# A change to a kernel

A Trainium2 kernel in Tile. Each change is traced through the code before it is run; then its result is given, and at the end why.

## The inputs

From the reference program:

~~~python
D_MODEL = 1024
BATCH = 1
SEQ = 512
DEPTH = 2
N_EVEN = (DEPTH + 1) // 2
N_ODD = DEPTH // 2
RET_HEADS = 4
RET_DK = 128
RET_DV = 256
RET_CHUNK = 128
ROPE_BASE = 10000.0
RET_QK = RET_HEADS * RET_DK
RET_V = RET_HEADS * RET_DV
SSM_HEADS = 16
SSM_HEADDIM = 64
SSM_DINNER = SSM_HEADS * SSM_HEADDIM
SSM_STATE = 128
SSM_GROUPS = 2
SSM_CONV = 4
SSM_CHUNK = 128
SSM_XBC = SSM_DINNER + 2 * SSM_GROUPS * SSM_STATE
EVEN_SPLITS = [RET_QK, RET_QK, RET_V, RET_V, SSM_DINNER, SSM_XBC, SSM_HEADS]
EVEN_IN = sum(EVEN_SPLITS)
EVEN_MIX = RET_V + SSM_DINNER
CONF_DIM = D_MODEL // 2
CONF_KERNEL = 31
S5_DIM = D_MODEL // 2
S5_GROUP = 16
S5_GROUPS = S5_DIM // S5_GROUP
S5_STATE = 64
ODD_IN = 2 * CONF_DIM + S5_DIM
ODD_MIX = CONF_DIM + S5_DIM
D_FF = 2816
FFN_CONV = 3
EPS = 1e-6
kernel_name = "hybrid_retention_ssd_conformer_s5_trunk"
F32 = jnp.float32
_first_inputs = setup_inputs
_narrow_inputs = setup_inputs
~~~

The reference program's inputs, by name, type and shape:

~~~text
x: float32 [1, 512, 1024]
mix_norm: float32 [2, 1024]
e_w_in: float32 [1, 1024, 5648]
e_conv_w: float32 [1, 4, 1536]
e_conv_b: float32 [1, 1536]
e_dt_bias: float32 [1, 16]
e_a_log: float32 [1, 16]
e_d: float32 [1, 16]
e_ssm_norm: float32 [1, 1024]
e_w_out: float32 [1, 2048, 1024]
o_w_in: float32 [1, 1024, 1536]
o_dw_w: float32 [1, 31, 512]
o_dw_b: float32 [1, 512]
o_ln_g: float32 [1, 512]
o_ln_b: float32 [1, 512]
o_a_re: float32 [1, 32, 64]
o_a_im: float32 [1, 32, 64]
o_b_re: float32 [1, 32, 64, 16]
o_b_im: float32 [1, 32, 64, 16]
o_c_re: float32 [1, 32, 16, 64]
o_c_im: float32 [1, 32, 16, 64]
o_d: float32 [1, 512]
o_log_step: float32 [1, 32]
o_glu_w: float32 [1, 512, 512]
o_w_out: float32 [1, 1024, 1024]
ffn_norm: float32 [2, 1024]
ffn_w_up: float32 [2, 1024, 5632]
ffn_dw_w: float32 [2, 3, 5632]
ffn_dw_b: float32 [2, 5632]
ffn_w_down: float32 [2, 2816, 1024]
final_norm: float32 [1024]
~~~

## The kernel

This version passes the check below. Parts that the changes do not touch are left out, as marked.

~~~python
import math
from contextlib import nullcontext
import numpy as np
import concourse.bass as bass
import concourse.tile as tile
from concourse import mybir
F32 = mybir.dt.float32
F32R = mybir.dt.float32r
I32 = mybir.dt.int32
AF = mybir.ActivationFunctionType
ALU = mybir.AluOpType
P = 128
T = 512
NT = T // P
D = 1024
KC = D // P
DFF = 2816
NFF = DFF // P
EPS = 1e-6
RH = 4
SH = 16
NPAIR = SH // 2
POOLTAPS = {0: range(1, 31)}
PECONV = (2, 3)
# ... lines 25 to 30 left out
class Trunk:
    def __init__(self, ctx, tc, ins):
# ... lines 33 to 35 left out
        pool = lambda name, bufs, **kw: ctx.enter_context(tc.tile_pool(name=name, bufs=bufs, **kw))
# ... lines 37 to 48 left out
        self.onec = self.const.tile([P, 1], F32, name="onec")
        nc.vector.memset(self.onec, 1.0)
        nc.scalar.activation(self.small("warm", [P, 1], 1), self.onec, AF.Square)
        self.x = [self.xp.tile([P, T], F32, name=f"x{c}") for c in range(KC)]
    def unpack(self, name, items, eng):
        t = self.const.tile([P, sum(n for _, n in items)], F32, name=name)
        eng.dma_start(t, self.ins[name])
        at = 0
        for k, n in items:
            self.c[k] = t[:, at:at + n]
            at += n
    def pp(self, name):
        return self.psum.tile([P, T], F32, name=name, tag="pp", bufs=4)
    def ps(self, name):
        return self.psum.tile([P, T], F32, name=name, tag="ps", bufs=4)
    def tmp(self, name, n=T, dt=F32):
        return self.tp.tile([P, n], dt, name=name, tag="tmp", bufs=6)
    def slot(self, name, dt=F32):
        return self.sl.tile([P, T], dt, name=name, tag="slot", bufs=56)
    def small(self, name, shape, bufs=2, dt=F32):
        return self.sm.tile(shape, dt, name=name, tag=name, bufs=bufs)
    def wload(self, ap, n, eng=None):
        nc = self.nc
        raw = self.wp.tile([P, 1024], F32, name="wraw", tag="wraw", bufs=4)
        hi = self.wp.tile([P, 1024], F32R, name="whi", tag="whi", bufs=3)
        lo = self.wp.tile([P, 1024], F32R, name="wlo", tag="wlo", bufs=3)
        nc.sync.dma_start(raw[:, :n], ap)
        nc.scalar.copy(hi[:, :n], raw[:, :n])
        (eng or nc.vector).tensor_tensor(lo[:, :n], raw[:, :n], hi[:, :n].bitcast(F32), op=ALU.subtract)
        return hi, lo
    def split(self, src, hi, lo):
        self.nc.scalar.copy(hi, src)
        return self.nc.vector.tensor_tensor(lo, src, hi.bitcast(F32), op=ALU.subtract)
    def mm3(self, out, w, x, start, stop):
        mm = self.nc.tensor.matmul
        mm(out, lhsT=w[0], rhs=x[0], start=start, stop=False)
        mm(out, lhsT=w[0], rhs=x[1], start=False, stop=False)
        self.mark = mm(out, lhsT=w[1], rhs=x[0], start=False, stop=stop)
    def proj(self, out, ap, xs, start=True, stop=True, w=None, eng=None):
        nk = len(xs)
        hi, lo = w or self.wload(ap, nk * P, eng)
        for k in range(nk):
            s = slice(k * P, (k + 1) * P)
            self.mm3(out, (hi[:, s], lo[:, s]), xs[k], start and k == 0, stop and k == nk - 1)
    def rsqrt(self, v, shape, name):
        nc = self.nc
        y = self.small(name + "_y", shape)
        b = self.small(name + "_b", shape)
        i = self.small(name + "_i", shape, dt=I32)
        nc.vector.tensor_scalar(i, v.bitcast(I32), 1, None, op0=ALU.arith_shift_right)
        nc.vector.tensor_scalar(y.bitcast(I32), i, -1.0, float(0x5F3759DF), op0=ALU.mult, op1=ALU.add)
        for _ in range(3):
            nc.vector.tensor_tensor(b, y, y, op=ALU.mult)
            nc.vector.scalar_tensor_tensor(b, b, -0.5, v, op0=ALU.mult, op1=ALU.mult)
            nc.vector.scalar_tensor_tensor(y, b, 1.5, y, op0=ALU.add, op1=ALU.mult)
        return y
    def stat_add(self, st, src):
        nc = self.nc
        if "acc" not in st:
            st["acc"] = self.tmp("acc")
            nc.scalar.activation(st["acc"], src, AF.Square)
        else:
            sq = self.tmp("sq")
            nc.scalar.activation(sq, src, AF.Square)
            nc.vector.tensor_tensor(st["acc"], st["acc"], sq, op=ALU.add)
    def rstd_cols(self, acc, n, name):
        nc = self.nc
        p = self.ps("pstat")
        for t in range(NT):
            nc.tensor.matmul(p[:, t:t + 1], lhsT=acc[:, t * P:(t + 1) * P], rhs=self.onec, start=True, stop=True)
        v = self.small(name + "_v", [P, NT])
        nc.vector.tensor_scalar(v, p[:, :NT], 1.0 / n, EPS, op0=ALU.mult, op1=ALU.add)
        return self.rsqrt(v, [P, NT], name)
    def rows(self, col):
        nc = self.nc
        p = self.ps("prow")
        for t in range(NT):
            nc.tensor.transpose(p[:, t * P:(t + 1) * P], col[:, t:t + 1].to_broadcast([P, P]), self.ident)
        r = self.tp.tile([P, T], F32, name="R", tag="R", bufs=2)
        nc.vector.tensor_copy(r, p)
        return r
    def norm_begin(self, gname):
        return dict(g=self.c["g_" + gname], h=[None] * KC)
    def norm_chunk(self, st, c, stat=True):
        nc = self.nc
        x = self.x[c]
        hi = self.slot("xh", F32R)
        lo = self.slot("xl", F32R)
        g = st["g"][:, c:c + 1]
        nc.scalar.activation(hi, x, AF.Copy, scale=g)
        nc.vector.scalar_tensor_tensor(lo, x, g, hi.bitcast(F32), op0=ALU.mult, op1=ALU.subtract)
        st["h"][c] = (hi, lo)
        if stat:
            self.stat_add(st, x)
    def norm_end(self, st):
        st["col"] = self.rstd_cols(st["acc"], D, "rs")
        st["R"] = self.rows(st["col"])
    def ffn(self, l, st, nxt, aside=None, out=None):
# ... lines 147 to 174 left out
        nst = self.norm_begin(nxt)
        spans = [slice(k, min(k + 8, NFF)) for k in range(0, NFF, 8)]
        wdn = lambda c, s: ins[f"wdn{l}"][c, :, s.start * P:s.stop * P]
        for c in range(KC if out is None else KC - 1):
            p = self.pp("pdn")
# ... lines 180 to 184 left out
            else:
                self.stat_add(nst, self.x[c])
                self.gain(nst, c, slice(0, T))
        if out is None:
            return nst
        c = KC - 1
        w = [self.wload(wdn(c, s), (s.stop - s.start) * P) for s in spans]
        HT = T // 2
        for t in range(2):
            ts = slice(t * HT, (t + 1) * HT)
            p = self.pp("pdn")[:, :HT]
            for i, s in enumerate(spans):
# ... lines 197 to 202 left out
    def gain(self, st, c, ts):
        self.nc.gpsimd.tensor_scalar(self.x[c][:, ts], self.x[c][:, ts], st["g"][:, c:c + 1], 1.0, op0=ALU.mult,
                                     op1=ALU.mult)
    def finish(self, st, half, out):
        nc = self.nc
        ts = slice(half * T // 2, (half + 1) * T // 2)
        last = self.tmp("sq")[:, :T // 2]
        nc.scalar.activation(last, self.x[KC - 1][:, ts], AF.Square)
        self.gain(st, KC - 1, ts)
        if half == 0:
            st["p"] = self.ps("pstat")
            for t in range(NT):
                nc.tensor.matmul(st["p"][:, t:t + 1], lhsT=st["acc"][:, t * P:(t + 1) * P], rhs=self.onec, start=True,
                                 stop=True)
        p = st["p"][:, 2 * half:]
        for t in range(2):
            mark = nc.tensor.matmul(p[:, NT + t:NT + t + 1], lhsT=last[:, t * P:(t + 1) * P], rhs=self.onec, start=True,
                                    stop=True)
        v = self.small("fin_v", [P, 2])
        nc.vector.tensor_scalar(v, p[:, :2], 1.0 / D, EPS, op0=ALU.mult, op1=ALU.add)
        nc.vector.scalar_tensor_tensor(v, p[:, NT:NT + 2], 1.0 / D, v, op0=ALU.mult, op1=ALU.add)
        rs = self.rsqrt(v, [P, 2], "fin")
        for t in range(2):
            row = slice((2 * half + t) * P, (2 * half + t + 1) * P)
            for i in range(2):
                p = self.ps("pfin") if i else self.pp("pfin")
                with self.tc.issue_after(mark.ins):
                    for c in range(4):
# ... lines 231 to 237 left out
    def load_params(self):
        self.unpack("c2", PACK2, self.nc.gpsimd)
        self.dw = [self.c[f"dw{l}"].rearrange("p (j k) -> p j k", k=3) for l in range(2)]
        self.db = [self.c[f"db{l}"] for l in range(2)]
    def load_x(self):
# ... lines 243 to 245 left out
        for c in range(KC):
            nc.sync.dma_start(self.x[c], self.ins["xT"][c])
            self.norm_chunk(st, c, False)
            if c in WV0:
                n = min([k for k in (*WV0, KC) if k > c]) - c
# ... lines 251 to 256 left out
    def even(self, st):
        nc = self.nc
        ins = self.ins
        C = self.c
        tri, cb, dtb, alog, dsk, snw = [C[k] for k in ("tri", "cb", "dtb", "alog", "dsk", "snw")]
        cw = C["cw"].rearrange("p (j k) -> p j k", k=4)
        ones = self.const.tile([P, P], F32, name="ones")
        nc.vector.memset(ones, 1.0)
        xs = st["h"]
        def cproj(j, w=None):
            p = self.pp("pxbc")
            self.proj(p, ins["wxbc"][j], xs, w=w)
            return p
        mm = nc.tensor.matmul
        pv = [self.ps("pv0") for _ in range(NT)]
        for k in range(KC):
            hi, lo = st["w"][k]
            for t in range(NT):
                xh, xl = [x[:, t * P:(t + 1) * P] for x in xs[k]]
                o = pv[t][:, :272]
                mm(o, lhsT=xh, rhs=hi, start=k == 0, stop=False)
                mm(o, lhsT=xh, rhs=lo, start=False, stop=False)
                mm(o, lhsT=xl, rhs=hi, start=False, stop=k == KC - 1)
        CH = [P, NT, SH]
        sm = lambda n: self.small(n, CH, bufs=1)
        xd, e, z, z2, q, dt, dA, acs, dec, cdl = [sm("dt" + str(i)) for i in range(10)]
        v0 = [(self.slot("vh", F32R), self.slot("vl", F32R)) for _ in range(2)]
        for t in range(NT):
            self.split(pv[t][:, :256], *[v[:, 256 * (t % 2):256 * (t % 2) + 256] for v in v0[t // 2]])
            nc.scalar.copy(xd[:, t, :], pv[t][:, 256:272])
        first = [cproj(8), cproj(10)]
        for c in range(KC):
            self.stat_add(st, self.x[c])
        self.norm_end(st)
        R, col = st["R"], st["col"]
        bc = lambda t: t.unsqueeze(1).to_broadcast(CH)
        for t in range(NT):
            nc.vector.scalar_tensor_tensor(xd[:, t, :], xd[:, t, :], col[:, t:t + 1], dtb, op0=ALU.mult, op1=ALU.add)
# ... lines 295 to 306 left out
        ea = self.const.tile([P, SH], F32, name="ea")
        nc.scalar.activation(ea, alog, AF.Exp)
        nc.vector.scalar_tensor_tensor(dA, dt, -1.0, bc(ea), op0=ALU.mult, op1=ALU.mult)
        flat = lambda t: t.rearrange("p c h -> p (c h)")
        p = self.ps("pacs")
        nc.tensor.matmul(p[:, 0:64], lhsT=tri, rhs=flat(dA), start=True, stop=True)
        nc.tensor.matmul(p[:, 64:128], lhsT=ones, rhs=flat(dA), start=True, stop=True)
        nc.vector.tensor_copy(flat(acs), p[:, 0:64])
        nc.vector.tensor_tensor(flat(dec), p[:, 64:128], flat(acs), op=ALU.subtract)
        nc.scalar.activation(dec, dec, AF.Exp)
        nc.scalar.activation(flat(cdl), p[:, 64:128], AF.Exp)
        p = self.ps("pacsT")
        for c in range(NT):
            nc.tensor.matmul(p[:SH, c * P:(c + 1) * P], lhsT=dA[:, c, :], rhs=tri, start=True, stop=True)
        acsT = self.tmp("acsT")
        nc.scalar.copy(acsT[:SH], p[:SH])
        acd = self.dram.tile([SH, T], F32, name="acd")
        self.dma_mark = nc.gpsimd.dma_start(acd, acsT[:SH])
# ... lines 325 to 339 left out
        def group(g):
            pre = first if g == 0 else [None, None]
            Bt, Ct[g] = conv(8 + g, "BT", pre[0]), conv(10 + g, "CT", pre[1])
            p = self.ps("pcb")
            for c in range(NT):
                s = slice(c * P, (c + 1) * P)
                nc.tensor.matmul(p[:, s], lhsT=Bt[:, s], rhs=Ct[g][:, s], start=True, stop=True)
            m = self.slot("cbm")
            nc.vector.tensor_tensor(m.rearrange("p (c i) -> p c i", i=P), p.rearrange("p (c i) -> p c i", i=P),
                                    tri.unsqueeze(1).to_broadcast([P, NT, P]), op=ALU.mult)
            cbm[g] = m
            p = self.ps("pBk")
            for c in range(NT - 1):
                s = slice(c * P, (c + 1) * P)
                nc.tensor.transpose(p[:, s], Bt[:, s], self.ident)
            b = self.slot("Bk")
            nc.scalar.copy(b[:, :384], p[:, :384])
            Bk[g] = b
        mix = [None] * 16
        def pair(pr, grp):
# ... lines 360 to 369 left out
            E = self.slot("E")
# ... lines 371 to 373 left out
            for h in range(2):
                for c in range(NT):
                    s = slice(c * P, (c + 1) * P)
                    nc.vector.tensor_scalar(ar[h][:, s], ar[h][:, s], acs[:, c, 2 * pr + h:2 * pr + h + 1], 0.0,
                                            op0=ALU.subtract, op1=ALU.min)
                nc.scalar.activation(ar[h], ar[h], AF.Exp)
                nc.vector.tensor_tensor(ar[h], ar[h], cbm[g], op=ALU.mult)
            p = self.ps("pX")
            for c in range(NT):
                s = slice(c * P, (c + 1) * P)
                nc.tensor.transpose(p[:, s], xc[:, s], self.ident)
            X = self.slot("X")
            v4 = lambda t: t.rearrange("p (c h q) -> p c h q", h=2, q=64)
            hb = lambda t, n: t[:, :n, 2 * pr:2 * pr + 2].unsqueeze(3).to_broadcast([P, n, 2, 64])
            nc.vector.tensor_tensor(v4(X), v4(p), hb(dt, NT), op=ALU.mult)
            XD = self.slot("XD")
            nc.vector.tensor_tensor(v4(XD[:, :384]), v4(X[:, :384]), hb(dec, NT - 1), op=ALU.mult)
            p = self.ps("pst")
            for c in range(NT - 1):
                s = slice(c * P, (c + 1) * P)
                nc.tensor.matmul(p[:, s], lhsT=Bk[g][:, s], rhs=XD[:, s], start=True, stop=True)
            pv = self.slot("prev")
            nc.scalar.copy(pv[:, 0:P], p[:, 0:P])
            for c in range(1, NT - 1):
                for h in range(2):
                    a0, a1 = (c - 1) * P + h * 64, c * P + h * 64
                    nc.vector.scalar_tensor_tensor(pv[:, a1:a1 + 64], pv[:, a0:a0 + 64],
                                                   cdl[:, c, 2 * pr + h:2 * pr + h + 1], p[:, a1:a1 + 64],
                                                   op0=ALU.mult, op1=ALU.add)
            po = self.ps("pyo")
            for c in range(1, NT):
                s = slice(c * P, (c + 1) * P)
                nc.tensor.matmul(po[:, s], lhsT=pv[:, (c - 1) * P:c * P], rhs=Ct[g][:, s], start=True, stop=True)
            pd = self.ps("pyd")
            for h in range(2):
                for c in range(NT):
                    s = slice(c * P, (c + 1) * P)
                    nc.tensor.matmul(pd[64 * h:64 * h + 64, s], lhsT=X[:, c * P + 64 * h:c * P + 64 * h + 64],
                                     rhs=ar[h][:, s], start=True, stop=True)
            y = self.slot("y")
            nc.vector.scalar_tensor_tensor(y, xc, dsk[:, pr:pr + 1], pd, op0=ALU.mult, op1=ALU.add)
# ... lines 415 to 419 left out
        def group_norm(g, grp, ys):
            Rg = self.rows(self.rstd_cols(grp["acc"], 512, "gn"))
            for i in range(4):
                pr = 4 * g + i
                y = ys[i]
                nc.vector.scalar_tensor_tensor(y, y, snw[:, pr:pr + 1], Rg, op0=ALU.mult, op1=ALU.mult)
                hi, lo = self.slot("mh", F32R), self.slot("ml", F32R)
                self.split(y, hi, lo)
                mix[8 + pr] = (hi, lo)
# ... lines 429 to 434 left out
        def rot(ap, name):
            p = self.pp("pqk")
            self.proj(p, ap, xs)
            o = self.slot(name)
            t2 = self.tmp("rot")
            nc.scalar.copy(t2[0:64], p[64:128])
            nc.scalar.copy(t2[64:128], p[0:64])
            nc.vector.tensor_tensor(o, p, cosR, op=ALU.mult)
            nc.vector.tensor_tensor(t2, t2, sinR, op=ALU.mult)
            nc.vector.tensor_tensor(o, o, t2, op=ALU.add)
            return o
        def values(h):
            pv = [self.pp("pv") for _ in range(2)]
            wv = [self.wload(ins["wv"][h - 1, half], 1024) for half in range(2)]
            for t in range(NT):
                o = pv[t // 2][:, 256 * (t % 2):256 * (t % 2) + 256]
                ts = slice(t * P, (t + 1) * P)
                for kc in range(KC):
                    hi, lo = wv[kc // 4]
                    s = slice((kc % 4) * 256, (kc % 4) * 256 + 256)
                    mm(o, lhsT=xs[kc][0][:, ts], rhs=hi[:, s], start=kc == 0, stop=False)
                    mm(o, lhsT=xs[kc][0][:, ts], rhs=lo[:, s], start=False, stop=False)
                    mm(o, lhsT=xs[kc][1][:, ts], rhs=hi[:, s], start=False, stop=kc == KC - 1)
            v = [(self.slot("vh", F32R), self.slot("vl", F32R)) for _ in range(2)]
            for i in range(2):
                self.split(pv[i], *v[i])
            return v
        def head(h):
# ... lines 463 to 467 left out
            for a in range(NT):
                n = T - a * P
                p = self.ps("psc")
                nc.tensor.matmul(p[:, :n], lhsT=k[:, a * P:(a + 1) * P], rhs=q[:, a * P:], start=True, stop=True)
                s = self.tmp("sT")
                nc.vector.scalar_tensor_tensor(s[:, :n], p[:, :n], col[:, a:a + 1], tab[:, :n], op0=ALU.mult,
# ... lines 474 to 479 left out
            for f in range(2):
# ... lines 481 to 485 left out
                gs.append(g)
            py = [self.ps("py") for _ in range(2)]
            bs = self.small("bs", [P, NT, 6])
            mv = self.small("mv", [P, NT, 2])
# ... lines 490 to 502 left out
            for b in range(NT):
                s = slice(256 * (b % 2), 256 * (b % 2) + 256)
                nc.scalar.activation(yn[b // 2][:, s], py[b // 2][:, s], AF.Identity, scale=rs[:, b:b + 1],
                                     bias=nm[:, b:b + 1])
            for f in range(2):
                p = self.ps("pyT")
                for b in range(NT):
                    c0 = 256 * (b % 2) + f * P
# ... lines 511 to 515 left out
        def outp(k0, c, last=None):
            p = self.pp("po")
            self.proj(p, ins["weo"][c, :, k0 * P:(k0 + 4) * P], mix[k0:k0 + 4])
            add = nc.vector.tensor_tensor(self.x[c], self.x[c], p, op=ALU.add)
            if last is not None:
                self.norm_chunk(last, c)
            return add
# ... lines 523 to 526 left out
        def run(*prs):
            for pr in prs:
                ys[pr // 4].append(pair(pr, grp[pr // 4]))
        def outs(k0, half, last=None):
            for c in range(4 * half, 4 * half + 4):
                self.add_mark = outp(k0, c, last)
# ... lines 533 to 556 left out
    def s5_prep(self):
# ... lines 558 to 563 left out
        def sm(shape=S16):
            n_[0] += 1
            return self.s5p.tile(shape, F32, name=f"s5_{n_[0]}")
        def ld(name, shape):
            t = sm(shape)
            nc.gpsimd.dma_start(t, ins[name])
            return t
        with self.tc.issue_after(self.dma_mark.ins), self.tc.issue_after(self.add_mark.ins):
            lr, li, ls = ld("s5ar", S16), ld("s5ai", S16), ld("s5ls", S16)
            half = lambda: [t for s_ in [self.slot("s5m")] for t in
                            (s_[:, :256].rearrange("p (a c) -> p a c", c=16),
                             s_[:, 256:].rearrange("p (a c) -> p a c", c=16))]
            (br, bi), (cr, ci), (bbr, bbi), (bt, nci) = half(), half(), half(), half()
            for t_, n in ((br, "s5br"), (bi, "s5bi"), (cr, "s5cr"), (ci, "s5ci")):
                nc.gpsimd.dma_start(t_, ins[n])
            step, x, th, k, m1, m8, s, c, si, co = [sm() for _ in range(10)]
            magic = 12582912.0
            t, t2_, xc, kk = [sm() for _ in range(4)]
            ki = self.s5p.tile(S16, I32, name="s5ki")
# ... lines 583 to 595 left out
            dv = nc.vector.tensor_tensor
            pexp(step, ls)
            dv(x, lr, step, op=ALU.mult)
            pexp(m1, x)
            dv(m8, m1, m1, op=ALU.mult)
            dv(m8, m8, m8, op=ALU.mult)
            dv(m8, m8, m8, op=ALU.mult)
            dv(th, li, step, op=ALU.mult)
            nc.vector.tensor_scalar(k, th, 1.0 / (2 * math.pi), magic, op0=ALU.mult, op1=ALU.add)
            nc.vector.tensor_scalar(k, k, -magic, None, op0=ALU.add)
# ... lines 606 to 628 left out
            dv(t, e, li, op=ALU.mult)
            dv(fi, fi, t, op=ALU.subtract)
            dv(fi, fi, den, op=ALU.mult)
            nc.vector.tensor_scalar(nci, ci, -1.0, None, op0=ALU.mult)
# ... lines 633 to 639 left out
            def cmul(o_r, o_i, ar, ai, xr, xi, t):
                tt(o_r, ar, xr, op=ALU.mult)
                tt(t, ai, xi, op=ALU.mult)
                tt(o_r, o_r, t, op=ALU.subtract)
                tt(o_i, ar, xi, op=ALU.mult)
                tt(t, ai, xr, op=ALU.mult)
                tt(o_i, o_i, t, op=ALU.add)
            eng.memset(pr[:, :, 0], 1.0)
            eng.memset(pi[:, :, 0], 0.0)
            for m in (1, 2, 4):
                b = lambda t: t[:, :, m:m + 1].to_broadcast([P, 16, m])
                d, r = slice(m + 1, 2 * m + 1), slice(1, m + 1)
                cmul(pr[:, :, d], pi[:, :, d], pr[:, :, r], pi[:, :, r], b(pr), b(pi), pt[:, :, 0:m])
            S256 = [P, 16, 16]
            b = lambda t: t.unsqueeze(2).to_broadcast(S256)
            cmul(bbr, bbi, b(fr), b(fi), br, bi, bt)
            pw2_ = self.slot("s5p2")
# ... lines 657 to 662 left out
            self.w1d = self.dram.tile([2, 4, P, T], F32, name="w1d")
            self.w2d = self.dram.tile([2, 64, 8, T], F32, name="w2d")
            self.tpd = self.dram.tile([P, 8, 8, 64], F32, name="tpd")
            self.rotd = self.dram.tile([3, 2, P, T], F32, name="rotd")
# ... lines 667 to 680 left out
        W = {}
        def rot(h):
            a, b_, c_, d_ = [self.slot(n) for n in ("rotc", "rots", "rott", "rho")]
            v = lambda t: t.rearrange("p (a k) -> p a k", k=64)
            hs = slice(8 * h, 8 * h + 8)
            eng.memset(v(a)[:, :, 0], 1.0)
            eng.memset(v(b_)[:, :, 0], 0.0)
            for n in range(6):
                m = 1 << n
                bc = lambda t: t[:, hs].unsqueeze(2).to_broadcast([P, 8, m])
                d, r = slice(m, 2 * m), slice(0, m)
                cmul(v(a)[:, :, d], v(b_)[:, :, d], v(a)[:, :, r], v(b_)[:, :, r], bc(rots[n][0]), bc(rots[n][1]),
                     v(c_)[:, :, r])
# ... lines 694 to 697 left out
        def weights(q):
            qs = slice(4 * q, 4 * q + 4)
            sh = [P, 4, 8, 16]
            v = lambda t: t.rearrange("p (a j c) -> p a j c", a=4, j=8)
            pw = lambda t: t[:, qs, :].unsqueeze(3).to_broadcast(sh)
            mt = lambda t: t[:, qs, :].unsqueeze(2).to_broadcast(sh)
            w1r, w1i, w2r, w2i, t1, t2 = [self.slot(n) for n in ("w1r", "w1i", "w2r", "w2i", "s5t", "s5u")]
            cmul(v(w1r), v(w1i), pw(qr), pw(qi), mt(bbr), mt(bbi), v(t1))
            V = nc.vector.tensor_tensor
            V(v(w2r), pw(wr), mt(cr), op=ALU.mult)
            V(v(t2), pw(wi), mt(nci), op=ALU.mult)
            V(w2r, w2r, t2, op=ALU.add)
            V(v(w2i), pw(wr), mt(nci), op=ALU.mult)
            V(v(t2), pw(wi), mt(cr), op=ALU.mult)
            V(w2i, w2i, t2, op=ALU.subtract)
            W[q] = (w1r, w1i, w2r, w2i, t1, t2)
        def store(q):
            w1r, w1i, w2r, w2i, t1, t2 = W.pop(q)
            for ri, w in enumerate((w2r, w2i)):
                for g2 in range(2):
                    dma(self.w2d[ri].rearrange("n b (a g x) -> n (b a) g x", a=2, g=2)[:, 4 * q:4 * q + 4, g2, :],
                        w[64 * g2:64 * g2 + 64].rearrange("n (a x) -> n a x", a=4))
            for ri, (w, o) in enumerate(((w1r, t1), (w1i, t2))):
                p = self.ps("pw1")
                for i in range(4):
                    s = slice(i * P, (i + 1) * P)
                    nc.tensor.transpose(p[:, s], w[:, s], self.ident)
                nc.scalar.copy(o, p)
                dma(self.w1d[ri, q], o)
            p = self.ps("pG")
            for a in range(4):
                o = p[:, a * 32:a * 32 + 32]
                c = slice((4 * q + a) * 32, (4 * q + a) * 32 + 32)
                nc.tensor.matmul(o, lhsT=w1r[:, a * P:(a + 1) * P], rhs=cdr[:, c], start=True, stop=False)
                nc.tensor.matmul(o, lhsT=w1i[:, a * P:(a + 1) * P], rhs=cdi[:, c], start=False, stop=True)
            nc.vector.tensor_tensor(gt[:, q * P:(q + 1) * P], gt[:, q * P:(q + 1) * P], p[:, :P], op=ALU.add)
        def toep():
            for i in range(8):
                n = P - 16 * i
                dma(self.tpd[0:n, :, i, :], gt[16 * i:, :].rearrange("p (b x) -> p b x", b=8))
                if i:
                    dma(self.tpd[n:, :, i, :], zt[n:, :].rearrange("p (b x) -> p b x", b=8))
        nop = lambda q: None
        for f, q in ((weights, 0), (weights, 1), (nop, 0), (store, 0), (weights, 2), (store, 1), (weights, 3), (store, 2),
                     (rot, 0), (store, 3), (rot, 1), (nop, 0)):
            f(q)
            yield
        toep()
    def odd(self, st):
        nc = self.nc
        ins = self.ins
        xs = st["h"]
        kb, lg, lb = [self.c[k] for k in ("kb", "lg", "lb")]
        kw = self.c["kw"].rearrange("p (i k) -> p i k", k=31)
        mm = nc.tensor.matmul
        V = nc.vector.tensor_tensor
        cin, cv = [None] * 4, [None] * 4
        def glu_in(i):
            pa = self.pp("pca")
            self.proj(pa, ins["wca"][i], xs)
            pg = self.pp("pcg")
            self.proj(pg, ins["wcg"][i], xs)
            if "R" not in st:
                self.norm_end(st)
            R = st["R"]
            if i in PECONV:
                a = self.tmp("ca")
            else:
                a = self.tp.tile([P, T], F32, name="cp", tag="cp", bufs=2) if i in POOLTAPS else self.slot("ca")
            b = self.tmp("cg")
            V(a, pa, R, op=ALU.mult)
            V(b, pg, R, op=ALU.mult)
            nc.scalar.activation(b, b, AF.Sigmoid)
            if i in PECONV:
                x2 = [self.slot("cx") for _ in range(2)]
                for g in range(2):
                    own, oth = slice(64 * g, 64 * g + 64), slice(64 - 64 * g, 128 - 64 * g)
                    V(x2[g][own], a[own], b[own], op=ALU.mult)
                    nc.vector.memset(x2[g][oth, 0:1], 0.0)
                    nc.scalar.copy(x2[g][oth, 1:], x2[g][own, :T - 1])
                cin[i] = x2
                return
            V(a, a, b, op=ALU.mult)
            cin[i] = a
            o = self.slot(f"cv{i}")
            nc.scalar.activation(o, a, AF.Identity, scale=kw[:, i, 30:31], bias=kb[:, i:i + 1])
            cv[i] = o
            pa = o
            if i in POOLTAPS and len(POOLTAPS[i]) < 30:
                pa = self.slot("cvp")
                nc.gpsimd.memset(pa, 0.0)
            for s in POOLTAPS.get(i, ()):
                t = self.tp.tile([P, T], F32, name="prod", tag="prod", bufs=1)
                nc.gpsimd.tensor_scalar(t, a, kw[:, i, 30 - s:31 - s], 1.0, op0=ALU.mult, op1=ALU.mult)
                nc.gpsimd.tensor_tensor(pa[:, s:], pa[:, s:], t[:, :T - s], op=ALU.add)
            cvp[i] = pa
        cvp = {}
        def conv(i, shifts=range(1, 31), after=None):
            a = cv[i]
            shifts = [s for s in shifts if s not in POOLTAPS.get(i, ())]
            for n, s in enumerate(shifts):
                with self.tc.issue_after(after.ins) if after and not n else nullcontext():
                    nc.vector.scalar_tensor_tensor(a[:, s:], cin[i][:, :T - s], kw[:, i, 30 - s:31 - s], a[:, s:],
                                                   op0=ALU.mult, op1=ALU.add)
        def conv_loads(i):
            for h in range(4):
                t = self.slot("kd")
                ld(t, ins["kd"][PECONV.index(i), :, h * T:(h + 1) * T])
                kd.setdefault(i, []).append(t)
        def conv_pe(i):
            p = self.ps("pcv")
            for j in range(16):
                s = 2 * j
                for g in range(2):
                    w = kd[i][j // 4][:, (j % 4) * P + 64 * g:(j % 4) * P + 64 * g + 64]
                    mm(p[64 * g:64 * g + 64, s:], lhsT=w, rhs=cin[i][g][:, :T - s], start=j == 0, stop=j == 15)
            cv[i] = cvp[i] = self.slot(f"cv{i}")
            nc.scalar.activation(cv[i], p, AF.Identity, bias=kb[:, i:i + 1])
        us, sst, kd = {}, {}, {}
        def s5_state(q):
            p = self.pp("pu")
            self.proj(p, ins["wu"][q], xs)
            if "R" not in st:
                self.norm_end(st)
            uf = self.slot("uf")
            V(uf, p, st["R"], op=ALU.mult)
            u2 = [self.slot("u2")[:64].rearrange("p (g x) -> p g x", g=4) for _ in range(2)]
            for b in range(2):
                p = self.ps("pu2")
                for j in range(4):
                    nc.tensor.transpose(p[:64, j * P:(j + 1) * P], uf[:, 4 * b + j::8], self.ident)
                for e in range(2):
                    nc.scalar.copy(u2[e].rearrange("p g (j c) -> p j g c", c=16)[:, 4 * b:4 * b + 4],
                                   p[:64].rearrange("p (j g c) -> p j g c", j=4, g=8)[:, :, 4 * e:4 * e + 4])
            p = self.ps("puT")
            for g in range(8):
                nc.tensor.transpose(p[:, g * 64:g * 64 + 64], u2[g // 4][:, g % 4, :], self.ident[:64, :64])
            u = self.slot("us")
            nc.scalar.copy(u, p)
            us[q] = u
            w1, rot = s5w[q]
            co, si, rho = rot[:, 0, :], rot[:, 1, :], s5rho[q // 2][:, 256 * (q % 2):256 * (q % 2) + 256]
            p = self.ps("pS")
            for ri in range(2):
                for g in range(8):
                    a = 256 * ri + 64 * (g // 2)
                    mm(p[64 * (g % 2):64 * (g % 2) + 64, a:a + 64], lhsT=w1[ri][:, g * 64:g * 64 + 64],
                       rhs=u[:, g * 64:g * 64 + 64], start=True, stop=True)
            pr, pi = p[:, :256], p[:, 256:]
            t = [self.tmp("s5rot", 256) for _ in range(4)]
            V(t[0], pr, co, op=ALU.mult)
            V(t[1], pi, si, op=ALU.mult)
            V(t[0], t[0], t[1], op=ALU.add)
            V(t[2], pi, co, op=ALU.mult)
            V(t[3], pr, si, op=ALU.mult)
            V(t[2], t[2], t[3], op=ALU.subtract)
            nc.vector.tensor_tensor_scan(t[1], rho, t[0], 0.0, op0=ALU.mult, op1=ALU.add)
            nc.vector.tensor_tensor_scan(t[3], rho, t[2], 0.0, op0=ALU.mult, op1=ALU.add)
            t0, t2 = t[0], t[2]
            t4, t5 = self.tmp("s5rot", 256), self.tmp("s5rot", 256)
            V(t0, t[1], co, op=ALU.mult)
            V(t2, t[3], si, op=ALU.mult)
            V(t4, t[3], co, op=ALU.mult)
            V(t5, t[1], si, op=ALU.mult)
            s_ = self.slot("sst")
            sv = s_.rearrange("p (a g k) -> p a g k", a=4, g=2)
            nc.vector.memset(sv[:, :, :, 0], 0.0)
            kv = lambda x, g2: x[64 * g2:64 * g2 + 64].rearrange("p (a k) -> p a k", k=64)[:, :, :63]
            for g2 in range(2):
                V(sv[0:64, :, g2, 1:], kv(t0, g2), kv(t2, g2), op=ALU.subtract)
                V(sv[64:128, :, g2, 1:], kv(t4, g2), kv(t5, g2), op=ALU.add)
            sst[q] = s_
        ss = [None] * 4
        def s5_y(q):
            y2 = [self.slot("y2")[:64].rearrange("p (i x) -> p i x", i=4) for _ in range(2)]
            p = self.ps("pY")
            for gl in range(4):
                for step in range(2):
                    for b in range(2):
                        tp_, w2 = outw[q][b]
                        g = 4 * b + gl
                        ks = slice(g * 64, g * 64 + 64)
                        o = p[64 * b:64 * b + 64, gl * P:(gl + 1) * P]
                        if step == 0:
                            mm(o, lhsT=us[q][:, ks],
                               rhs=tp_.rearrange("p (i g c) -> p i g c", i=8, g=4)[:, :, gl, :], start=True, stop=False)
                        else:
                            mm(o, lhsT=sst[q][:, ks], rhs=w2[:, gl * P:(gl + 1) * P], start=False, stop=True)
            for b in range(2):
                for e in range(2):
                    nc.scalar.copy(y2[e].rearrange("p i (g c) -> p g i c", c=16)[:, 4 * b:4 * b + 4],
                                   p[64 * b:64 * b + 64].rearrange("p (g i c) -> p g i c", g=4, i=8)[:, :, 4 * e:4 * e + 4])
            return y2
        def s5_gelu(q, y2):
            p = self.ps("pyT")
            for i in range(8):
                nc.tensor.transpose(p[:, i * 64:i * 64 + 64], y2[(7 - i) // 4][:, (7 - i) % 4, :], self.ident[:64, :64])
            s_ = self.slot("sg")
            nc.scalar.activation(s_.rearrange("p (k i) -> p i k", i=8), p.rearrange("p (i k) -> p i k", i=8),
                                 AF.Gelu_apprx_tanh)
            ss[q] = s_
        ld = nc.sync.dma_start
        s5w, s5rho, outw, y2 = {}, {}, {}, {}
        sx, ev = [None] * 4, [None] * 4
        def s5_loads(q):
            w1 = [self.slot("w1") for _ in range(2)]
            for ri in range(2):
                ld(w1[ri], self.w1d[ri, q])
            rot = self.slot("rot").rearrange("p (r x) -> p r x", r=2)
            ld(rot, self.rotd[0:2, q // 2, :, 256 * (q % 2):256 * (q % 2) + 256].rearrange("r p x -> p r x"))
            s5w[q] = (w1, rot)
            if q % 2 == 0:
                rho = self.slot("rho")
                ld(rho, self.rotd[2, q // 2])
                s5rho[q // 2] = rho
        def out_loads(r):
            outw[r] = []
            for b in range(2):
                tp_, w2 = self.slot("toep"), self.slot("w2")
                ld(tp_, self.tpd[:, 2 * r + b].rearrange("p i x -> p (i x)"))
                ld(w2, self.w2d[:, :, 2 * r + b, :].rearrange("r n x -> (r n) x"))
                outw[r].append((tp_, w2))
        def s5_split(q):
            s5_gelu(q, y2[q])
            hi, lo = self.slot("sh", F32R), self.slot("slo", F32R)
            ev[q] = self.split(ss[q], hi, lo)
            sx[q] = (hi, lo)
        glu_in(0)
        s5_loads(0)
        s5_loads(1)
        s5_state(0)
        glu_in(1)
        s5_state(1)
        s5_loads(2)
        s5_loads(3)
        s5_state(2)
        s5_state(3)
        for i in PECONV:
            conv_loads(i)
        glu_in(2)
        for q in range(4):
            out_loads(q)
        glu_in(3)
        conv_pe(2)
        y2[0] = s5_y(0)
        for q in range(1, 4):
            y2[q] = s5_y(q)
            s5_split(q - 1)
        s5_split(3)
        conv_pe(3)
        conv(1)
        mix = [None] * 8
        for m in range(4):
            p = self.pp("pgl")
            self.proj(p, ins["wgl"][m], sx)
            t = self.tmp("sgm")
            sig = nc.scalar.activation(t, p, AF.Sigmoid)
            V(t, t, ss[m], op=ALU.mult)
            hi, lo = self.slot("mh", F32R), self.slot("ml", F32R)
            ev.append(self.split(t, hi, lo))
            mix[4 + m] = (hi, lo)
        def out_s5(cs):
            for c in cs:
                p = self.pp("po")
                self.proj(p, ins["woo"][c, :, 4 * P:], mix[4:])
                V(self.x[c], self.x[c], p, op=ALU.add)
        out_s5(range(2))
        bs, mv = self.small("bs4", [P, NT, 4, 6], 1), self.small("mv", [P, NT, 2])
        pt = [self.ps("pLN") for _ in range(NT)]
        with self.tc.issue_after(self.mark.ins):
            for i in (2, 3, 0, 1):
                for t in range(NT):
                    s = slice(i * P, (i + 1) * P)
                    nc.tensor.transpose(pt[t][:, s], cv[i][:, t * P:(t + 1) * P], self.ident)
                    nc.vector.bn_stats(bs[:, t, i, :], pt[t][:, s])
        for t in range(NT):
            nc.vector.bn_aggr(mv[:, t, :], bs[:, t])
        with self.tc.issue_after(sig.ins):
            nc.scalar.activation(self.small("warm", [P, 1], 1), self.onec, AF.Silu)
        ve = self.small("ve", [P, NT])
        nc.vector.tensor_scalar(ve, mv[:, :, 1], EPS, None, op0=ALU.add)
        rs = self.rsqrt(ve, [P, NT], "gr")
        nm = self.small("nm", [P, NT])
        nc.vector.scalar_tensor_tensor(nm, mv[:, :, 0], -1.0, rs, op0=ALU.mult, op1=ALU.mult)
        zs = []
        for t in range(NT):
            z = self.slot("ln")
            if t % 2 == 0:
                nc.scalar.activation(z, pt[t], AF.Identity, scale=rs[:, t:t + 1], bias=nm[:, t:t + 1])
            else:
                nc.vector.tensor_scalar(z, pt[t], rs[:, t:t + 1], nm[:, t:t + 1], op0=ALU.mult, op1=ALU.add)
            zs.append(z)
        out_s5(range(2, KC))
        for i in range(4):
            p = self.ps("pLNT")
            for t in range(NT):
                nc.tensor.transpose(p[:, t * P:(t + 1) * P], zs[t][:, i * P:(i + 1) * P], self.ident)
            z = self.tmp("lnc")
            nc.scalar.activation(z, p, AF.Silu, scale=lg[:, i:i + 1], bias=lb[:, i:i + 1])
            hi, lo = self.slot("mh", F32R), self.slot("ml", F32R)
            self.split(z, hi, lo)
            mix[i] = (hi, lo)
        nst = self.norm_begin("ffn1")
        for c in range(KC):
            p = self.pp("po")
            self.proj(p, ins["woo"][c, :, :4 * P], mix[:4])
            nc.vector.tensor_tensor(self.x[c], self.x[c], p, op=ALU.add)
            self.norm_chunk(nst, c)
        return nst
def wtiles(w):
    k, m = w.shape
    return w.reshape(k // P, P, m // P, P).transpose(2, 1, 0, 3).reshape(m // P, P, k)
def chunks(v):
    return np.moveaxis(v.reshape(-1, P, *v.shape[1:]), 1, 0)
def tables():
    i = np.arange(P)
    ident = np.eye(P, dtype=np.float32)
    tri = (i[:, None] <= i[None, :]).astype(np.float32)
    inv = np.float32(10000.0) ** (-np.arange(0, P, 2, dtype=np.float32) / np.float32(P))
    ang = (np.arange(T, dtype=np.float32)[None, :] * inv.astype(np.float32)[:, None]).astype(np.float64)
    cos = np.concatenate([np.cos(ang), np.cos(ang)]).astype(np.float32)
    sin = np.concatenate([-np.sin(ang), np.sin(ang)]).astype(np.float32)
    logg = np.log1p(-(2.0 ** (-5.0 - np.arange(RH))))
    diff = np.arange(T)[None, :] - i[:, None]
    ret = np.where(diff >= 0, np.exp(np.maximum(diff, 0) * logg[:, None, None]) * P ** -0.5, 0.0).astype(np.float32)
    return dict(ident=ident, tri=tri, cosT=cos, sinT=sin, ret=ret)
def layout(i):
    n = {k: np.asarray(v) for k, v in i.items()}
    o = tables()
    o["xT"] = n["x"][0].T.reshape(KC, P, T)
    c = {"ident": o.pop("ident"), "tri": o.pop("tri")}
    for name, v in (("mix0", n["mix_norm"][0]), ("ffn0", n["ffn_norm"][0]), ("mix1", n["mix_norm"][1]),
                    ("ffn1", n["ffn_norm"][1]), ("final", n["final_norm"])):
        c["g_" + name] = chunks(v)
    for l in range(2):
        o[f"wup{l}"] = wtiles(n["ffn_w_up"][l])
        o[f"wdn{l}"] = wtiles(n["ffn_w_down"][l])
        c[f"dw{l}"] = chunks(n["ffn_dw_w"][l].T)
        c[f"db{l}"] = chunks(n["ffn_dw_b"][l])
    w = n["e_w_in"][0]
    o["wq"], o["wk"] = wtiles(w[:, 0:512]), wtiles(w[:, 512:1024])
    o["wv"] = w[:, 1024:2048].reshape(2, 4, P, RH, 256).transpose(3, 0, 2, 1, 4)[1:].reshape(RH - 1, 2, P, 1024)
    o["wg"], o["wz"], o["wxbc"] = wtiles(w[:, 2048:3072]), wtiles(w[:, 3072:4096]), wtiles(w[:, 4096:5632])
    o["wv0"] = np.concatenate([w[:, 1024:1280].reshape(KC, P, 256), w[:, 5632:].reshape(KC, P, SH)],
                              axis=2).transpose(1, 0, 2).reshape(P, KC * 272)
    c["cw"], c["cb"] = chunks(n["e_conv_w"][0].T), chunks(n["e_conv_b"][0])
    c["dtb"] = np.tile(n["e_dt_bias"][0][None], (P, 1))
    c["alog"] = np.tile(n["e_a_log"][0][None], (P, 1))
# ... lines 1046 to 1060 left out
    c["lg"], c["lb"] = chunks(n["o_ln_g"][0]), chunks(n["o_ln_b"][0])
    gn = lambda v: np.moveaxis(v.reshape(16, P, *v.shape[2:]), 1, 0)
    o["s5ar"], o["s5ai"] = gn(n["o_a_re"][0]), gn(n["o_a_im"][0])
    o["s5ls"] = gn(np.repeat(n["o_log_step"][0][:, None], 64, axis=1))
# ... lines 1065 to 1077 left out
def trunk(tc, ins, out):
    from contextlib import ExitStack
    with ExitStack() as ctx:
        k = Trunk(ctx, tc, ins)
        st = k.load_x()
        st = k.even(st)
        st = k.ffn(0, st, "mix1", k.s5_prep())
        st = k.odd(st)
        k.ffn(1, st, "final", out=out)
def kernel(**inputs):
    import concourse.bacc as bacc
    from concourse.bass_utils import run_bass_kernel_spmd
    nc = bacc.Bacc("TRN2", target_bir_lowering=False, num_devices=1)
    arrays, ins = {}, {}
    for name, a in layout(inputs).items():
        arrays[f"in_{name}_dram"] = a
        ins[name] = nc.dram_tensor(f"in_{name}_dram", a.shape, mybir.dt.from_np(a.dtype), kind="ExternalInput").ap()
    out = nc.dram_tensor("out_0_dram", (T, D), F32, kind="ExternalOutput").ap()
# ... lines 1096 to 1100 left out
~~~

## The check

Each version is built for the chip and then run in the instruction-level simulator with its race detector on. The run must end, and the outputs must be finite and agree with the reference within bounds. A version can fail by a data race, a semaphore race, a deadlock, NaN or inf, wrong values, a read of memory that it has not written, or a refusal by the build. The simulator fills memory that was never written with NaN and refuses most reads of bytes that still belong to an earlier tile. Tile gives a tile its slot at its first write; tiles of one tag take their slots in the order in which the code first writes them, while other ready work may be reordered; a deadlock over slots is found when the kernel is built.

## Change 1, to the kernel above

~~~diff
--- before.py
+++ after.py
@@ -860,33 +860,36 @@
             V(t4, t[3], co, op=ALU.mult)
             V(t5, t[1], si, op=ALU.mult)
             s_ = self.slot("sst")
-            sv = s_.rearrange("p (a g k) -> p a g k", a=4, g=2)
+            sv = s_.rearrange("p (r a k) -> p r a k", r=2, a=4)
             nc.vector.memset(sv[:, :, :, 0], 0.0)
-            kv = lambda x, g2: x[64 * g2:64 * g2 + 64].rearrange("p (a k) -> p a k", k=64)[:, :, :63]
-            for g2 in range(2):
-                V(sv[0:64, :, g2, 1:], kv(t0, g2), kv(t2, g2), op=ALU.subtract)
-                V(sv[64:128, :, g2, 1:], kv(t4, g2), kv(t5, g2), op=ALU.add)
-            sst[q] = s_
+            kv = lambda x: x.rearrange("p (a k) -> p a k", k=64)[:, :, :63]
+            V(sv[:, 0, :, 1:], kv(t0), kv(t2), op=ALU.subtract)
+            V(sv[:, 1, :, 1:], kv(t4), kv(t5), op=ALU.add)
+            sst[q] = sv
         ss = [None] * 4
         def s5_y(q):
             y2 = [self.slot("y2")[:64].rearrange("p (i x) -> p i x", i=4) for _ in range(2)]
-            p = self.ps("pY")
+            pe = [self.ps("pY") for _ in range(2)]
             for gl in range(4):
-                for step in range(2):
+                for step in range(3):
                     for b in range(2):
                         tp_, w2 = outw[q][b]
                         g = 4 * b + gl
                         ks = slice(g * 64, g * 64 + 64)
-                        o = p[64 * b:64 * b + 64, gl * P:(gl + 1) * P]
+                        o = pe[gl % 2][64 * b:64 * b + 64, (gl // 2) * P:(gl // 2 + 1) * P]
                         if step == 0:
                             mm(o, lhsT=us[q][:, ks],
                                rhs=tp_.rearrange("p (i g c) -> p i g c", i=8, g=4)[:, :, gl, :], start=True, stop=False)
                         else:
-                            mm(o, lhsT=sst[q][:, ks], rhs=w2[:, gl * P:(gl + 1) * P], start=False, stop=True)
+                            n = slice(64 * (gl % 2), 64 * (gl % 2) + 64)
+                            mm(o, lhsT=sst[q][n, step - 1, g // 2, :], rhs=w2[n, step - 1, gl // 2, :], start=False,
+                               stop=step == 2)
             for b in range(2):
                 for e in range(2):
-                    nc.scalar.copy(y2[e].rearrange("p i (g c) -> p g i c", c=16)[:, 4 * b:4 * b + 4],
-                                   p[64 * b:64 * b + 64].rearrange("p (g i c) -> p g i c", g=4, i=8)[:, :, 4 * e:4 * e + 4])
+                    for g2 in range(2):
+                        nc.scalar.copy(y2[e].rearrange("p i (b a g c) -> p b g a i c", b=2, a=2, g=2)[:, b, g2],
+                                       pe[g2][64 * b:64 * b + 64, :2 * P].rearrange("p (a i c) -> p a i c", a=2,
+                                                                                    i=8)[:, :, 4 * e:4 * e + 4])
             return y2
         def s5_gelu(q, y2):
             p = self.ps("pyT")
@@ -915,7 +918,11 @@
             for b in range(2):
                 tp_, w2 = self.slot("toep"), self.slot("w2")
                 ld(tp_, self.tpd[:, 2 * r + b].rearrange("p i x -> p (i x)"))
-                ld(w2, self.w2d[:, :, 2 * r + b, :].rearrange("r n x -> (r n) x"))
+                w2 = w2.rearrange("p (r a x) -> p r a x", r=2, a=2)
+                for g2 in range(2):
+                    for ri in range(2):
+                        ld(w2[64 * g2:64 * g2 + 64, ri],
+                           self.w2d[ri, :, 2 * r + b, :].rearrange("n (a g x) -> n a g x", a=2, g=2)[:, :, g2, :])
                 outw[r].append((tp_, w2))
         def s5_split(q):
             s5_gelu(q, y2[q])
~~~

### Trace

1. The hunks, in order.
- `s5_state`: the slot `sst` goes from `p (a g k)` to `p (r a k)`, r=2, a=4, k=64. Four half-height writes become two full-height writes. `sst[q]` now holds the view.
- `s5_y`, PSUM: one `pY` tile becomes two (`pe`, tag `ps`, bufs=4), chosen by `gl % 2`. The column block is `gl // 2`.
- `s5_y`, matmuls: three steps instead of two. Steps 1 and 2 contract over 64 partitions starting at 0 or 64.
- `s5_y`, evacuation: 4 ScalarE copies become 8, with new views of `y2` and `pe`.
- `out_loads`: one DMA into `w2` becomes four, with the view `p r a x`.

2. What the new `sst` holds. The matmul into `pS` writes group g at partitions `64 * (g % 2)` and columns `256 * ri + 64 * (g // 2)`. So t0, t2, t4 and t5 hold partition (g%2, n) and column (g//2, k). The old code put t0−t2 (real) on partitions 0..63 and t4+t5 (imaginary) on 64..127, with column block a*2+g2 = g. The new code writes `sv[:, 0, :, 1:]` = t0−t2 and `sv[:, 1, :, 1:]` = t4+t5, each [128, 4, 63]. Element (g2*64+n, r, a, k) is part r of state n of group 2a+g2. Is every byte written? The memset covers k=0 for all r, a, and the two writes cover k=1..63, which gives 2·4·64 = 512 columns on 128 partitions. All inputs and outputs start at partition 0, so no two SBUF inputs start in different quadrants.

3. What the new `w2` holds. `store` writes `w2d[ri]` as `n (b a) g x`, with index 4q+i on (b a) and g2 on g. A 512-column row is therefore (a=2, g=2, x=128), and the old `w2[:, gl*P:(gl+1)*P]` had gl = 2a+g on partitions (r n). The new load uses the same split `n (a g x) -> n a g x`, picks g2, and writes `w2[64*g2:64*g2+64, ri]`, shape [64, 2, 128] on both sides. The four DMAs cover (partitions 0..63, columns 0..255), (0..63, 256..511), (64..127, 0..255) and (64..127, 256..511): disjoint and complete. The last dimension is a contiguous run of 512 bytes, and the SBUF side takes its partitions from dim 0 only. `store` is printed and writes both ri and both g2 for q=0..3, so the source is filled. Tile tracks the `w2d` and `w2` accesses and supplies the waits.

4. The contraction by hand. The old term was the sum over (r, n) of sst[(r,n), g, k]·w2[(r,n), gl, x].
- gl=0, b=0: g=0, n=0:64, lhsT `sst[0:64, r, 0, :]` is group 0, rhs `w2[0:64, r, 0, :]` is local group 0.
- gl=1, b=1: g=5, n=64:128, a=2 gives group 2·2+1 = 5, rhs `w2[64:128, r, 0]` is local group 1.
- gl=3, b=1: g=7, a=3, g2=1 gives group 7, rhs a=1, g=1 gives local group 3.

Since g = 4b+gl, g%2 equals gl%2 throughout. Steps 1 and 2 supply r=0 and r=1, so the sum equals the old one. Operands are lhsT [64, 64], rhs [64, 128], output [64, 128], all float32. Both operands start on the same partition, as the Trainium skill's page "TensorE: Matmul & The Clock Gate" requires for the row of the tile position. The output start 64b gives the column.

5. Does a `start=True` clear the bits of an open group? The Trainium skill's page "PSUM — Partial Sum Buffer" states that the first matmul clears the bits over the whole bank for the quadrants it writes, and that matmuls complete in program order. Sequence in `pe[0]`: gl=0 step 0 b=0 (quadrants 0, 1, columns 0..127), step 0 b=1 (quadrants 2, 3), then steps 1 and 2 add. The two open groups lie in different quadrants. gl=2 starts on columns 128..255 only after gl=0 has stopped, and its start clears bits, not data. `pe[1]` runs the same with gl=1 and gl=3. The order of the writes to each tile is tracked, and each element gets one overwrite and two additions.

6. Do two row tiles write one bank? The same page warns that two TensorE writes from different row tiles of one tiling mode into one bank and quadrant collide. `pe[0]` receives gl=0, 2, whose 64-row matmuls all use rows 0..63. `pe[1]` receives gl=1, 3, all on rows 64..127. The line `o = pe[gl % 2][...]` and the line `n = slice(64 * (gl % 2), ...)` share one index, so each 64-row tile has its own PSUM tile, and two live tiles have different banks. What remains is step 0, a 128-row matmul, followed by a 64-row matmul onto the same region, and at gl=2 the reverse order in the same bank. These are two tiling modes, not two row tiles of one mode. The 128-row matmul occupies rows that include those of the 64-row one, so the pair cannot sit in disjoint row groups. The Trainium skill does not say more on a change of mode inside an accumulation group, and this stays the residual risk.

7. Evacuation indices. The old destination column was i·128 + (4b+gl)·16 + c. The new view `p i (b a g c)` gives b·64 + a·32 + g2·16 + c = (4b+2a+g2)·16 + c, the same place for gl = 2a+g2. The source `pe[g2][64b:64b+64, :256]` as (a=2, i=8, c=16) has group gl=2a+g2 in block a, which agrees with step 4. Both sides are [64, 2, 4, 16]. For e=1, b=1, g2=1: source i=4..7 on partitions 64..127, destination columns 80..95 and 112..127 of each i. The eight copies fill both `y2` tiles. Only columns 0..255 of each `pe` tile are read, and gl covers both blocks on both partition halves, so no unwritten PSUM is read. All readers are on ScalarE, and Tile orders them against TensorE by bank.

8. Slots of tag `ps`, bufs=4. First-write order: `pcv`, two `pY` (q=0), two `pY` (q=1), `pyT` (0), two `pY` (q=2), and so on. The fifth tile needs one earlier release. `pcv` frees after its activation, and each `pY` frees after its four copies into `y2`. Those copies need only `slot` tiles. `pyT` reads `y2`, whose copies precede it and release the `pY` tiles it may wait for. At most two `ps` tiles must be held together here, so no cycle forms. The tag `slot` gets the same tiles in the same first-write order: `sst`, `toep`, `w2`, `y2`. No space grows, and PSUM stays at 4 + 4 banks.

9. `__init__` and the remainder of `s5_prep` are partly left out, and nothing above rests on them.

10. Weighing. Layouts, sums and coverage agree with the old version, the written-bits are handled correctly, and slots do not cycle. The riskiest new access is the 64-row matmul from partitions 64..127 accumulating beside those from 0..63. It is closed by `o = pe[gl % 2][...]`, which gives each row tile its own bank. The mixed 128-row and 64-row group is a possible bank conflict, not a certain one. The version is expected to pass.

Verdict before the run: it passes the check (chance of passing: 85 in 100).

### Result

The version passed the check. It also gave the right result on a Trainium2 chip.

## Why change 1 passed

A near version failed with a data race:

~~~text
PsumBankConflict: PSUM bank conflict (core 0): PE WRITE(pY_7864) and the earlier PE WRITE(pY_7864) both use PSUM bank 3, partitions 0-31, and nothing orders them: the earlier instruction is PE instruction #4105 and engine PE is only synchronized with PE instructions through #4043. PSUM collision: two Tensor Engine matmuls from different row tiles (stationary operands at SBUF partitions 0 and 64, tiling mode 64x64) write the same PSUM bank quadrant (partitions 0-63 and 0-63) without ordering. The PE array runs different row tiles of one tiling mode concurrently; on trn2 this is NRT error 1004 (PSUM_COLLISION) at 4 or more fp32 columns per matmul and silently wrong sums at 1-2 columns.
[cut]
~~~

From that version to this one:

~~~diff
--- before.py
+++ after.py
@@ -870,5 +870,5 @@
         def s5_y(q):
             y2 = [self.slot("y2")[:64].rearrange("p (i x) -> p i x", i=4) for _ in range(2)]
-            p = self.ps("pY")
+            pe = [self.ps("pY") for _ in range(2)]
             for gl in range(4):
                 for step in range(3):
@@ -877,5 +877,5 @@
                         g = 4 * b + gl
                         ks = slice(g * 64, g * 64 + 64)
-                        o = p[64 * b:64 * b + 64, gl * P:(gl + 1) * P]
+                        o = pe[gl % 2][64 * b:64 * b + 64, (gl // 2) * P:(gl // 2 + 1) * P]
                         if step == 0:
                             mm(o, lhsT=us[q][:, ks],
@@ -887,6 +887,8 @@
             for b in range(2):
                 for e in range(2):
-                    nc.scalar.copy(y2[e].rearrange("p i (g c) -> p g i c", c=16)[:, 4 * b:4 * b + 4],
-                                   p[64 * b:64 * b + 64].rearrange("p (g i c) -> p g i c", g=4, i=8)[:, :, 4 * e:4 * e + 4])
+                    for g2 in range(2):
+                        nc.scalar.copy(y2[e].rearrange("p i (b a g c) -> p b g a i c", b=2, a=2, g=2)[:, b, g2],
+                                       pe[g2][64 * b:64 * b + 64, :2 * P].rearrange("p (a i c) -> p a i c", a=2,
+                                                                                    i=8)[:, :, 4 * e:4 * e + 4])
             return y2
         def s5_gelu(q, y2):
~~~

The change cuts the 128-row state contraction into matmuls over 64 partitions, `n = slice(64 * (gl % 2), 64 * (gl % 2) + 64)`, so even `gl` uses PE rows 0..63 and odd `gl` rows 64..127. The deciding rule stands in the message and in the Trainium skill's page "PSUM — Partial Sum Buffer": two row tiles of one tiling mode must not write one bank and quadrant without ordering, and queue order does not provide it.

The near version kept `p = self.ps("pY")` with `o = p[64 * b:64 * b + 64, gl * P:(gl + 1) * P]`, so all four `gl` shared one bank. The message names that: two PE writes to `pY_7864`, bank 3, stationary operands at partitions 0 and 64, mode 64x64, output partitions 0-63. The pair is likely the b=0 state matmuls of an even and an odd `gl`; different columns did not separate them. The original kernel used the same single tile safely because all its matmuls there spanned 128 rows.

The line `o = pe[gl % 2][...]` shares its index with `n`: `pe[0]` gets rows 0..63 only, `pe[1]` rows 64..127 only, among the 64-row matmuls, and two live tiles have separate banks. The third listed hunk only moves the copies to match. The near version on a chip: not run.

The trace in hindsight. The forecast was right. Step 6 decided it, by tying `pe[gl % 2]` to `n` and naming the row-tile collision that the near version met. One step is false: step 9 says that nothing above it rests on the left-out lines, while steps 3 and 8 do. The doubt in steps 6 and 10, a 128-row matmul and 64-row matmuls in one accumulation group and bank, raised no conflict in the simulator, and the chip run gave the right result; the mix stands in the passing version. Step 6 argued that point by inference, not by a stated rule, and left it open as the residual risk. Step 8 assumed four banks for each of `pp` and `ps`, with the pool declared in left-out lines of `__init__`, and step 3 relied on `dma` and some of `w2r`'s inputs, also defined out of view.

To carry over. When a change splits a 128-row contraction into 64-row matmuls whose operands start at partitions 0 and 64, check that the index choosing the operand rows also chooses the PSUM tile, or that the two are ordered, so that the two row tiles never write the same bank and quadrant without ordering. Disjoint columns of one bank do not separate them.
